# A change to a kernel

A Trainium2 kernel in Tile. Each change is traced through the code before it is run; then its result is given, and at the end why.

## The inputs

From the reference program:

~~~python
D_MODEL = 1024
BATCH = 1
SEQ = 512
DEPTH = 2
DEC_BATCH = 1
DEC_SEQ = 512
PAST_LEN = 128
N_MIXERS = 2
D_INNER = D_MODEL
HEAD_DIM = 64
N_HEADS = D_INNER // HEAD_DIM
DECAY_LORA = max(32, int(round(1.8 * D_MODEL ** 0.5 / 32)) * 32)
ICLR_LORA = max(32, int(round(1.8 * D_MODEL ** 0.5 / 32)) * 32)
N_SHIFT_MIX = 7
LNX_EPS = 64e-5
RMS_EPS = 1e-6
GRID_W = 64
WIN_ROWS = 8
WIN_COLS = 16
Q_COL_BLOCK = 16
KEY_COL_SPAN = Q_COL_BLOCK + WIN_COLS
NEG_INF = -1e30
kernel_name = 'hybrid_rwkv7_natten2d_gated_encoder'
_drawn_inputs = setup_inputs
def setup_inputs(seed: int = 0) -> dict:
    key = jax.random.key(seed)
    ks = jax.random.split(key, 32)
    f32 = jnp.float32
    nrm = lambda kk, shape, scale: jax.random.normal(kk, shape, f32) * scale
    na = (DEPTH + 1) // 2
    nb = DEPTH // 2
    E, D = D_INNER, D_MODEL
    return {
        'x_prompt': nrm(ks[0], (BATCH, SEQ, D), 1.0),
        'x_sample': nrm(ks[1], (DEC_BATCH, DEC_SEQ, D), 1.0),
        'pre_norm_g': 1.0 + nrm(ks[2], (DEPTH, D), 0.05),
        'post_norm_g': 1.0 + nrm(ks[3], (DEPTH, D), 0.05),
        'rk_mu': jax.random.uniform(ks[4], (na, N_SHIFT_MIX, D), f32),
        'rk_w_r': nrm(ks[5], (na, D, E), D ** -0.5),
        'rk_w_k': nrm(ks[6], (na, D, E), D ** -0.5),
        'rk_w_v': nrm(ks[7], (na, D, E), D ** -0.5),
        'rk_w_z': nrm(ks[8], (na, D, E), D ** -0.5),
        'rk_w0': jax.random.uniform(ks[9], (na, 2, E), f32, minval=-6.5, maxval=-1.5),
        'rk_w1': nrm(ks[10], (na, 2, D, DECAY_LORA), D ** -0.5),
        'rk_w2': nrm(ks[11], (na, 2, DECAY_LORA, E), 0.1 * DECAY_LORA ** -0.5),
        'rk_a0': nrm(ks[12], (na, 2, E), 0.1),
        'rk_a1': nrm(ks[13], (na, 2, D, ICLR_LORA), D ** -0.5),
        'rk_a2': nrm(ks[14], (na, 2, ICLR_LORA, E), 0.1 * ICLR_LORA ** -0.5),
        'rk_k_k': 0.85 + nrm(ks[15], (na, E), 0.05),
        'rk_k_a': 1.0 + nrm(ks[16], (na, E), 0.05),
        'rk_r_k': nrm(ks[17], (na, N_HEADS, HEAD_DIM), 0.1),
        'rk_lnx_w': 1.0 + nrm(ks[18], (na, E), 0.05),
        'rk_lnx_b': nrm(ks[19], (na, E), 0.02),
        'rk_w_o': nrm(ks[20], (na, E, D), E ** -0.5),
        'na_w_in': nrm(ks[21], (nb, D, 4 * E), D ** -0.5),
        'na_b_in': nrm(ks[22], (nb, 4 * E), 0.02),
        'na_rpb': nrm(ks[23], (nb, N_HEADS, 2 * WIN_ROWS - 1, 2 * WIN_COLS - 1), 0.1),
        'na_w_o': nrm(ks[24], (nb, E, D), E ** -0.5),
        'na_b_o': nrm(ks[25], (nb, D), 0.02),
    }
def setup_inputs(seed=0):
    import zlib
    import numpy as np
    out = dict(_drawn_inputs(seed))
    spreads = {}
    factors = {'rk_w1': 8.0, 'rk_w2': 8.0}
    for name, (base, spread) in spreads.items():
        noise = np.random.default_rng([zlib.crc32(name.encode()), seed]).standard_normal(out[name].shape)
        drawn = base * np.exp(spread * noise) if base else spread * noise
        out[name] = __import__('jax').numpy.asarray(drawn.astype(out[name].dtype))
    for name, factor in factors.items():
        out[name] = (out[name] * factor).astype(out[name].dtype)
    return out
~~~

## The kernel

This version passes the check below. Parts that the changes do not touch are left out, as marked.

~~~python
from contextlib import ExitStack
import numpy as np
import concourse.bass as bass
import concourse.tile as tile
from concourse import mybir
from concourse._compat import with_exitstack
F32 = mybir.dt.float32
F32R = mybir.dt.float32r
AF = mybir.ActivationFunctionType
ALU = mybir.AluOpType
AX = mybir.AxisListType
PSUM = bass.MemoryType.PSUM
DRAM = bass.MemoryType.DRAM
P = 128
T = 512
D = 1024
KT = D // P
NP = 8
NCH = 8
L = 64
HD = 64
# ... lines 22 to 24 left out
CDEC = 0.5 * float(np.exp(-0.5))
CV = {}
_n = 0
for _name, _w in (
    ("pre0", 8), ("pre1", 8), ("post0", 8), ("post1", 8), ("mu", 56), ("w0", 16), ("a0", 16),
    ("kk", 8), ("ka", 8), ("lnw", 8), ("lnb", 8), ("rk", 8), ("bin", 32), ("bo", 8),
):
    CV[_name] = _n
    _n += _w
# ... lines 34 to 43 stand in the diff
        self.nc = tc.nc
# ... lines 45 to 65 stand in the diff
        return self.dp.tile(list(shape), dt, tag=tag, name=self.name("d" + tag))
    def consts(self):
# ... lines 68 to 78 stand in the diff
        nc.vector.memset(self.ones, 1.0)
        self.eps = cp.tile([P, 2], F32, tag="eps", name="eps")
        nc.vector.memset(self.eps[:, 0:1], RMS_EPS)
        nc.vector.memset(self.eps[:, 1:2], LNX_EPS)
        self.dv = dv = cp.tile([P, 88], F32, tag="dv", name="dv")
        v = lambda n, w, o=0: self.cv[:, CV[n] + o:CV[n] + o + w]
        ts = nc.vector.tensor_scalar
        ts(dv[:, 0:32], v("w0", 32), 0.5, None, op0=ALU.mult)
        ts(dv[:, 32:40], v("ka", 8), 0.5, None, op0=ALU.mult)
        ts(dv[:, 40:48], v("ka", 8), -0.5, 1.0, op0=ALU.mult, op1=ALU.add)
        ts(dv[:, 48:56], v("bin", 8), 0.125, None, op0=ALU.mult)
        ts(dv[:, 56:64], v("bin", 8, 24), 0.5, None, op0=ALU.mult)
        ts(dv[:, 64:72], v("bin", 8, 16), 0.5, None, op0=ALU.mult)
        ts(dv[:, 72:80], v("lnw", 8), 0.5, None, op0=ALU.mult)
        ts(dv[:, 80:88], v("lnb", 8), 0.5, None, op0=ALU.mult)
    def vec(self, n, i):
        return self.cv[:, CV[n] + i:CV[n] + i + 1]
    def split(self, src, tag, bufs, eng=None):
        nc = self.nc
        hi = self.t(tag, [P, T], bufs, F32R)
        lo = self.t(tag, [P, T], bufs, F32R)
        nc.scalar.copy(hi, src)
        (eng or nc.gpsimd).tensor_tensor(lo, src, hi.bitcast(F32), op=ALU.subtract)
        return hi, lo
    def weight(self, src):
        nc = self.nc
        raw = self.t("raw", [P, KT * P], 2)
        nc.sync.dma_start(raw, src)
        hi = self.t("whi", [P, KT * P], 2, F32R)
        lo = self.t("wlo", [P, KT * P], 2, F32R)
# ... lines 109 to 124 stand in the diff
        for x in tiles:
            sq = self.t("sq", [P, T], 2)
            nc.scalar.activation(sq, x, AF.Square)
            if acc is None:
                acc = sq
            else:
                new = self.t("acc", [P, T], 2)
                (eng or nc.gpsimd).tensor_tensor(new, sq, acc, op=ALU.add)
                acc = new
        ps = self.p("pm")
        nc.tensor.matmul(ps, self.ones, acc, start=True, stop=True)
        sd = self.t("sq", [P, T], 2)
        nc.scalar.activation(sd, ps, AF.Sqrt, bias=self.eps[:, 0:1], scale=1.0 / D)
        out = self.t("rstd", [P, T], 1)
        nc.vector.reciprocal(out, sd)
        return out
    def project(self):
        nc = self.nc
        vt, gps, act = nc.vector, nc.gpsimd, nc.scalar
# ... lines 144 to 152 stand in the diff
            nc.sync.dma_start(d, src)
        wl, wm = [], []
        for q2 in range(2):
            raw = self.t("raw", [P, KT * P], 2)
            nc.sync.dma_start(raw.rearrange("p (q c) -> p q c", q=2), self.a["lora1"][2 * q2:2 * q2 + 2].rearrange("q p c -> p q c"))
            rv = raw.rearrange("p (q k c) -> p k q c", q=2, k=KT)
            m = self.t("whi", [P, KT, 2, 64], 2)
            for k in range(KT):
                for q in range(2):
                    vt.tensor_scalar(m[:, k, q], rv[:, k, q], self.vec("mu", 8 * (3 + 2 * q2 + q) + k), None, op0=ALU.mult)
            for src, dst in ((rv, wl), (m, wm)):
                for g in range(2):
                    hi = self.t("act", [P, 4, 2, 64], NACT, F32R)
                    lo = self.t("act", [P, 4, 2, 64], NACT, F32R)
                    sg = src[:, 4 * g:4 * g + 4]
# ... lines 168 to 172 left out
        for s in range(2):
            xs = []
# ... lines 175 to 205 left out
        def lerp(s, j, k):
            t = self.t("tmp", [P, T], 4)
            vt.scalar_tensor_tensor(t, xx[s, k], self.vec("mu", 8 * j + k), xn[s, k], op0=ALU.mult, op1=ALU.add)
            return t
        alt = lambda k: vt if k % 3 == 0 else gps
        xk = [[self.split(lerp(s, 1, k), "act", NACT, alt(k)) for k in range(KT)] for s in range(2)]
        for s in range(2):
            for k in range(KT):
                for kind, j in (("lr", 0), ("lv", 2)):
                    save(kind, s, k, lerp(s, j, k))
                save("lz", s, k, xn[s, k])
        xctx.close()
        def reload(kind, s):
            out = []
            for k in range(KT):
                t = self.t("tmp", [P, T], 4)
                nc.sync.dma_start(t, sp["l" + kind, s, k])
# ... lines 223 to 233 stand in the diff
        def column(kind, p, x, ssp=None):
            w = self.weight(self.a["w_" + kind][p])
# ... lines 236 to 260 stand in the diff
                act.activation(rn, ssp[s], AF.Sqrt)
                vt.tensor_scalar(rn, rn, 1e-12, None, op0=ALU.max)
                vt.reciprocal(rn, rn)
                sp["rn", s] = self.dram(f"rn{s}", [16, T])
                nc.sync.dma_start(sp["rn", s], rn)
        def lora2(p):
            raw = b("w2r", (P, 4 * P))
            nc.sync.dma_start(raw, self.a["lora2"][p])
            w2h = b("w2h", (P, 4, P), 1, F32R)
            w2l = b("w2l", (64, 4, P), 1, F32R)
            rv = raw.rearrange("p (a b) -> p a b", a=4)
            act.copy(w2h, rv)
            vt.tensor_tensor(w2l, rv[0:64], w2h[0:64].bitcast(F32), op=ALU.subtract)
            return w2h, w2l
        def prep(s, p, w2h, w2l):
# ... lines 276 to 280 left out
            kk = rb
            vt.scalar_tensor_tensor(kk, k, self.vec("kk", p), rb, op0=ALU.mult, op1=ALU.mult)
            kps = []
            for d in range(2):
                ths = []
                for q, bias in ((d, 8 * d + p), (2 + d, 16 + 8 * d + p)):
# ... lines 287 to 290 left out
                    th = b(f"th{q // 2}", n=2)
                    act.activation(th, ps, AF.Tanh, scale=0.5, bias=self.dv[:, bias:bias + 1])
                    ths.append(th)
                thw, tha = ths
                u = b("u")
                vt.tensor_scalar(u, thw, 1.0, None, op0=ALU.add)
                cw = thw
                if d == 0:
                    vt.tensor_tensor_scan(cw, self.scan[0], u, 0.0, op0=ALU.mult, op1=ALU.add)
                else:
                    vt.tensor_tensor_scan(cw[:, ::-1], self.scan[1][:, ::-1], u[:, ::-1], 0.0, op0=ALU.mult, op1=ALU.add)
                e1 = b("e1", (P, NCH, L + 1))
                pad = L * d
                gps.memset(e1[:, :, pad:pad + 1], 1.0)
                e1v, e0v = e1[:, :, 1 - d:L + 1 - d], e1[:, :, d:L + d]
# ... lines 306 to 552 stand in the diff
        for p in range(NP):
            w = self.weight(self.a[wname][p])
            for s in range(2):
                ps = self.gemm(w, xs[s])
                t = self.t(tag, [P, T], bufs)
                if bias:
                    nc.scalar.activation(t, ps, AF.Identity, bias=self.vec(bias, p))
                else:
                    nc.scalar.copy(t, ps)
                h[s].append(t)
        for s in range(2):
            rstd = self.rstd(h[s])
            for k in range(KT):
                x = self.t("tmp", [P, T], 3)
# ... lines 567 to 571 left out
    def layer0_out(self):
# ... lines 573 to 575 left out
        with ExitStack() as ctx:
            self.phase(ctx, pg=4, pm=2)
            xs = []
# ... lines 579 to 586 left out
    def attention(self):
        nc = self.nc
        vt, act, gps = nc.vector, nc.scalar, nc.gpsimd
        ctx = self.stack
        self.phase(ctx, pg=3, pt=1, po=1, pm=3)
        rows = lambda k: slice(k * P, (k + 1) * P)
        xs = []
# ... lines 594 to 608 left out
        for p in range(NP):
# ... lines 610 to 613 left out
            for c in range(4):
                w = self.weight(self.a["w_in"][8 * c + p])
                for s in range(2):
                    ps = self.gemm(w, xs[s])
                    if c == 0:
                        q[s] = self.t("q", [P, 4, 8, 16], 2)
                        act.activation(
                            q[s].rearrange("p n r j -> p r n j"), ps.rearrange("p (r n j) -> p r n j", r=8, n=4), AF.Identity,
                            scale=0.125, bias=self.dv[:, 48 + p:49 + p])
# ... lines 623 to 631 left out
                    else:
                        th = self.t("sq", [P, T], 2)
# ... lines 634 to 637 left out
            for s in range(2):
# ... lines 639 to 647 left out
                for n, c0 in enumerate(starts):
                    ty = (0, 1, 1, 2)[n]
                    pt = self.p("pt", (P, 2, 2, P))
                    for h in range(2):
                        hs = slice(64 * h, 64 * h + 64)
# ... lines 653 to 656 left out
                        sb = self.t("sb", [P, 256], 2)
# ... lines 658 to 662 left out
                        vt.tensor_scalar(sb, sb, mx[:, 3:4], None, op0=ALU.mult)
                        for e in range(2):
                            nc.tensor.transpose(pt[:, h, e], sb[:, e * P:(e + 1) * P], self.ident)
                    pts = self.t("pts", [P, 2, 2, P], 2)
                    act.copy(pts, pt)
# ... lines 668 to 671 left out
                                start=(e == 0), stop=(e == 1))
                g = self.t("tmp", [P, T], 3)
                vt.tensor_tensor(
                    g.rearrange("p (r n j) -> p r n j", r=8, n=4), op.rearrange("p n (r j) -> p r n j", r=8),
                    zb[s].rearrange("p (r n j) -> p r n j", r=8, n=4), op=ALU.mult)
# ... lines 677 to 682 stand in the diff
        self.attention()
@with_exitstack
def trunk_kernel(ctx, tc, a):
    Trunk(ctx, tc, a).run()
def _constants():
    c = np.zeros((P, NCC), np.float32)
    p = np.arange(P)
# ... lines 690 to 697 stand in the diff
    for j in range(8):
        ss[p, j, 2 * j + p // 64] = 1.0
    c[:, CC["ssel"]:CC["ssel"] + 128] = ss.reshape(P, 128)
    return c
def _bias_layout(rpb):
    h = rpb.shape[0]
    out = np.full((h, 8, 16, 3, 8, 32), NEG, np.float32)
    r, i, rk, j = np.meshgrid(np.arange(8), np.arange(16), np.arange(8), np.arange(32), indexing="ij")
    for ty, (blk, c0) in enumerate(((0, 0), (1, 8), (3, 32))):
        qc, kc = 16 * blk + i, c0 + j
        ws = np.clip(qc - 8, 0, 48)
        ok = (kc >= ws) & (kc < ws + 16)
        out[:, r[ok], i[ok], ty, rk[ok], j[ok]] = rpb[:, (rk - r + 7)[ok], (kc - qc + 15)[ok]]
    return out.reshape(h, P, 3 * 256)
# ... lines 712 to 714 left out
def _layout(i):
# ... lines 716 to 721 left out
    const = _constants()
# ... lines 723 to 729 left out
        "w_z": _tiles(i["rk_w_z"][0]), "w_o": _tiles(i["rk_w_o"][0]), "w_in": _tiles(i["na_w_in"][0]),
# ... lines 731 to 747 left out
~~~

## The check

Each version is built for the chip and then run in the instruction-level simulator with its race detector on. The run must end, and the outputs must be finite and agree with the reference within bounds. A version can fail by a data race, a semaphore race, a deadlock, NaN or inf, wrong values, a read of memory that it has not written, or a refusal by the build. The simulator fills memory that was never written with NaN and refuses most reads of bytes that still belong to an earlier tile. Tile gives a tile its slot at its first write; tiles of one tag take their slots in the order in which the code first writes them, while other ready work may be reordered; a deadlock over slots is found when the kernel is built.

## Change 1, to the kernel above

~~~diff
--- before.py
+++ after.py
@@ -34,10 +34,11 @@
 NCV = _n
 CC = {}
 _n = 0
-for _name, _w in (("ident", 128), ("i2", 64), ("maskf", 128), ("maskb", 128), ("bones", 128), ("scan", 516), ("ssel", 128)):
+for _name, _w in (("ident", 128), ("i2", 64), ("mstrict", 64), ("mr", 128), ("bones", 128), ("scan", 516), ("ssel", 128), ("mlane", 1024)):
     CC[_name] = _n
     _n += _w
 NCC = _n
+NKEEP = CC["mlane"]
 class Trunk:
     def __init__(self, ctx, tc, a):
         self.tc = tc
@@ -45,21 +46,27 @@
         self.a = a
         self.uid = 0
         self.stack = ctx
+        self.ps = {}
         self.cp = ctx.enter_context(tc.tile_pool(name="const", bufs=1))
         self.dp = ctx.enter_context(tc.tile_pool(name="scratch", bufs=1, space=DRAM))
         self.consts()
     def name(self, s):
         self.uid += 1
         return f"{s}_{self.uid}"
+    def pool(self, ctx, side="left"):
+        self.uid += 1
+        return ctx.enter_context(self.tc.tile_pool(name=f"sb{self.uid}", bufs=1, side=side, reuse_waits="tile"))
+    def banks(self, ctx, **banks):
+        for n, b in banks.items():
+            self.uid += 1
+            self.ps[n] = ctx.enter_context(self.tc.tile_pool(name=f"{n}{self.uid}", bufs=b, space=PSUM, reuse_waits="tile"))
     def phase(self, ctx, **banks):
-        tc = self.tc
-        self.uid += 1
-        self.sb = ctx.enter_context(tc.tile_pool(name=f"sb{self.uid}", bufs=1))
-        self.ps = {
-            n: ctx.enter_context(tc.tile_pool(name=f"{n}{self.uid}", bufs=b, space=PSUM)) for n, b in banks.items()
-        }
+        self.sb = self.pool(ctx)
+        self.banks(ctx, **banks)
     def t(self, tag, shape, bufs=1, dt=F32):
         return self.sb.tile(shape, dt, tag=tag, bufs=bufs, name=self.name(tag))
+    def f(self, tag, shape, bufs=1, dt=F32):
+        return self.front.tile(shape, dt, tag=tag, bufs=bufs, name=self.name(tag))
     def p(self, tag, shape=(P, T)):
         return self.ps[tag].tile(list(shape), F32, tag=tag, name=self.name(tag))
     def dram(self, tag, shape, dt=F32):
@@ -68,11 +75,11 @@
         nc, cp = self.nc, self.cp
         self.cv = cp.tile([P, NCV], F32, tag="cv", name="cv")
         nc.sync.dma_start(self.cv, self.a["vec"])
-        self.cc = cp.tile([P, NCC], F32, tag="cc", name="cc")
-        nc.sync.dma_start(self.cc, self.a["const"])
+        self.cc = cp.tile([P, NKEEP], F32, tag="cc", name="cc")
+        nc.sync.dma_start(self.cc, self.a["const"][:, 0:NKEEP])
         c = lambda n, w: self.cc[:, CC[n]:CC[n] + w]
         self.ident, self.i2, self.bones = c("ident", 128), c("i2", 64), c("bones", 128)
-        self.masks = (c("maskf", 128), c("maskb", 128))
+        self.mstrict, self.mr = c("mstrict", 64), (c("mr", 64), self.cc[:, CC["mr"] + 64:CC["mr"] + 128])
         self.scan = (c("scan", T), self.cc[:, CC["scan"] + 1:CC["scan"] + 1 + T])
         self.ssel = c("ssel", 128).rearrange("p (a b) -> p a b", a=8)
         self.ones = cp.tile([P, P], F32, tag="ones", name="ones")
@@ -109,16 +116,24 @@
         nc.scalar.copy(hi, raw)
         nc.gpsimd.tensor_tensor(lo, raw, hi.bitcast(F32), op=ALU.subtract)
         return hi, lo
-    def gemm(self, w, x):
+    def gemm_steps(self, w, x, tag="pg"):
         nc = self.nc
         hi, lo = w
-        ps = self.p("pg")
+        ps = self.p(tag)
         for k in range(KT):
             s = slice(k * P, (k + 1) * P)
             nc.tensor.matmul(ps, hi[:, s], x[k][0], start=(k == 0), stop=False)
             nc.tensor.matmul(ps, hi[:, s], x[k][1], start=False, stop=False)
             nc.tensor.matmul(ps, lo[:, s], x[k][0], start=False, stop=(k == KT - 1))
+            yield
         return ps
+    def gemm(self, w, x, tag="pg"):
+        g = self.gemm_steps(w, x, tag)
+        while True:
+            try:
+                next(g)
+            except StopIteration as r:
+                return r.value
     def rstd(self, tiles, eng=None):
         nc = self.nc
         acc = None
@@ -144,9 +159,10 @@
         NACT = 36
         sp = self.spill = {}
         ctx = ExitStack()
-        self.phase(ctx, pg=4, pm=4)
+        self.banks(self.mid, pf=1, pm=2)
+        self.phase(ctx, pg=4)
         xctx = ExitStack()
-        xp = xctx.enter_context(self.tc.tile_pool(name="xnxx", bufs=1))
+        xp = self.pool(xctx, "right")
         xt = lambda n: xp.tile([P, T + 2], F32, tag=n, bufs=16, name=self.name(n))
         def save(kind, s, p, src):
             sp[kind, s, p] = d = self.dram(f"{kind}{s}{p}", [P, T])
@@ -223,11 +239,12 @@
                 out.append(self.split(t, "act", NACT, alt(k)))
             return out
         pctx = ExitStack()
-        pp_ = pctx.enter_context(self.tc.tile_pool(name="prep", bufs=1))
+        pp_ = self.pool(pctx, "right")
+        right = [pp_]
         b = lambda tag, shape=(P, T), n=1, dt=F32: pp_.tile(list(shape), dt, tag=tag, bufs=n, name=self.name(tag))
         c3 = lambda t: t.rearrange("p (c t) -> p c t", c=NCH)
         for s in range(2):
-            sp["vt", s] = self.dram(f"vt{s}", [T, D])
+            sp["vt", s] = self.dram(f"vt{s}", [NCH, 4, 2, L, 2, P])
             for pb in range(4):
                 sp["ab", s, pb] = self.dram(f"ab{s}{pb}", [NCH, P, 2, 2, 4 * L])
                 sp["wc", s, pb] = self.dram(f"wc{s}{pb}", [P, 2, 2, NCH])
@@ -236,25 +253,25 @@
             for s in range(2):
                 ps = self.gemm(w, x[s])
                 o = self.t("stage", [P, T], 3)
-                if kind == "z":
-                    th = self.t("sq", [P, T], 2)
-                    act.activation(th, ps, AF.Tanh, scale=0.5)
-                    vt.scalar_tensor_tensor(o, th, 1.0, ps, op0=ALU.add, op1=ALU.mult)
-                else:
-                    act.copy(o, ps)
+                act.copy(o, ps)
                 save(kind, s, p, o)
                 if kind == "k":
                     sq = self.t("sq", [P, T], 2)
                     act.activation(sq, ps, AF.Square, scale=self.vec("kk", p))
                     nc.tensor.matmul(ssp[s], self.ssel[:, p, :], sq, start=(p == 0), stop=(p == NP - 1))
                 if kind == "v":
-                    vp = self.p("pm")
-                    for m in range(4):
-                        nc.tensor.transpose(vp[:, m * P:(m + 1) * P], o[:, m * P:(m + 1) * P], self.ident)
-                    vs = b("vs", n=2)
-                    act.copy(vs, vp)
-                    nc.sync.dma_start(
-                        sp["vt", s][:, p * P:(p + 1) * P].rearrange("(m t) c -> t m c", m=4), vs.rearrange("p (m c) -> p m c", m=4))
+                    vs = right[0].tile([P, 4, 2, P], F32, tag="vs", bufs=2, name=self.name("vs"))
+                    rev = self.t("stage", [P, T], 3)
+                    act.copy(rev, o[:, ::-1])
+                    for d, src in enumerate((o, rev)):
+                        vp = self.p("pm")
+                        for m in range(4):
+                            nc.tensor.transpose(vp[:, m * P:(m + 1) * P], src[:, m * P:(m + 1) * P], self.ident)
+                        act.copy(vs[:, :, d], vp.rearrange("p (m c) -> p m c", m=4))
+                    for j in range(2):
+                        for d in range(2):
+                            nc.sync.dma_start(
+                                sp["vt", s][j::2, p // 2, d, :, p % 2].rearrange("m t c -> t m c"), vs[64 * j:64 * j + 64, :, d])
         def keynorm(ssp):
             for s in range(2):
                 rn = self.t("tmp", [16, T], 4)
@@ -306,247 +323,374 @@
                 act.activation(e1v, c3(cw), AF.Exp, scale=-CDEC)
                 e2 = b("u")
                 act.activation(e2, cw, AF.Exp, scale=CDEC)
-                st = (lambda t: t) if d == 0 else (lambda t: t[:, ::-1])
                 wc = b("wc", (P, NCH), 2)
-                act.copy(st(wc), e1[:, :, L - pad])
+                act.copy(wc if d == 0 else wc[:, ::-1], e1[:, :, L - pad])
                 nc.sync.dma_start(sp["wc", s, p // 2][:, d, p % 2, :], wc)
                 ab = b("ab", (P, NCH, 4, L), 2)
-                abs_ = st(ab)
-                vt.scalar_tensor_tensor(abs_[:, :, 2], c3(kk), -0.5, e0v, op0=ALU.mult, op1=ALU.mult)
-                vt.tensor_tensor(abs_[:, :, 3], c3(r), e1v, op=ALU.mult)
+                def put(slot, fn, *xs):
+                    for par in range(2):
+                        e = (par + d) % 2
+                        if d == 0:
+                            v = [x[:, par::2] for x in xs]
+                        elif slot == 3:
+                            v = [x[:, 7 - par::-2] for x in xs]
+                        else:
+                            v = [x[:, 7 - par::-2, ::-1] for x in xs]
+                        fn(ab[:, par::2, 3 - slot if e else slot], *v)
+                mul = lambda o, x, y: vt.tensor_tensor(o, x, y, op=ALU.mult)
+                put(2, lambda o, x, y: vt.scalar_tensor_tensor(o, x, -0.5, y, op0=ALU.mult, op1=ALU.mult), c3(kk), e0v)
+                put(3, mul, c3(r), e1v)
                 pp = b("pp")
                 vt.tensor_scalar(pp, tha, self.dv[:, 32 + p:33 + p], self.dv[:, 40 + p:41 + p], op0=ALU.mult, op1=ALU.add)
                 kp = b(f"kp{d}")
                 gps.tensor_tensor(kp, pp, k, op=ALU.mult)
-                vt.tensor_tensor(abs_[:, :, 1 - d], c3(kp), c3(e2), op=ALU.mult)
+                put(1, mul, c3(kp), c3(e2))
                 bb = pp
                 vt.scalar_tensor_tensor(bb, tha, 1.0, kk, op0=ALU.add, op1=ALU.mult)
-                vt.tensor_tensor(abs_[:, :, d], c3(bb), c3(e2), op=ALU.mult)
+                put(0, mul, c3(bb), c3(e2))
                 kps.append(kp)
                 nc.sync.dma_start(sp["ab", s, p // 2][:, :, d, p % 2, :].rearrange("c p a -> p c a"), ab.rearrange("p c a t -> p c (a t)"))
             ks = kps[0]
             gps.tensor_tensor(ks, kps[0], kps[1], op=ALU.add)
             vt.scalar_tensor_tensor(ks, ks, self.vec("rk", p), r, op0=ALU.mult, op1=ALU.mult)
             save("ks", s, p, ks)
-        def bonus(s, p):
-            ks, v = b("k"), b("r")
-            nc.sync.dma_start(ks, sp["ks", s, p])
-            nc.sync.dma_start(v, sp["v", s, p])
-            bp = self.p("pm")
-            nc.tensor.matmul(bp, self.bones, ks, start=True, stop=True)
-            bv = b("bv")
-            vt.tensor_tensor(bv, bp, v, op=ALU.mult)
-            save("bv", s, p, bv)
-        ssp = [self.p("pm", (16, T)) for s in range(2)]
+        ssp2 = self.p("pf", (16, 2, T))
+        ssp = [ssp2[:, s] for s in range(2)]
         for p in range(NP):
             column("k", p, xk, ssp)
         keynorm(ssp)
-        todo = []
-        slots = [(kind, p) for kind in "rvz" for p in range(NP)]
-        units = [("prep", s, p) for p in range(NP) for s in range(2)]
+        units = [(s, p) for p in range(NP) for s in range(2)]
         done = 0
-        w2 = None
-        x = None
-        for n, (kind, p) in enumerate(slots):
+        fill = None
+        for n, (kind, p) in enumerate((kind, p) for kind in "rv" for p in range(NP)):
             if p == 0:
                 x = [reload(kind, s) for s in range(2)]
             column(kind, p, x)
-            want = min(16, (n * 16) // 22) if n < 23 else 16
-            want = min(want, 2 * (n + 1) if kind == "r" else 16)
+            want = min(16, 4 * (n + 1) // 3, 2 * (n + 1))
             while done < want:
-                _, us, up = units[done]
-                if us == 0:
-                    w2 = lora2(up)
-                prep(us, up, *w2)
+                s, q = units[done]
+                if s == 0:
+                    w2 = lora2(q)
+                prep(s, q, *w2)
                 done += 1
-            if kind == "z":
-                for s in range(2):
-                    bonus(s, p)
-        pctx.close()
+            if done == 16:
+                if fill is None:
+                    pctx.close()
+                    self.front = self.pool(self.mid, "right")
+                    fill = self.lead()
+                    right[0] = self.front
+                for _ in range(20):
+                    next(fill, None)
+        for _ in fill:
+            pass
         ctx.close()
-    def wkv(self, s, pb):
+    def form(self, s, pb):
         nc, sp = self.nc, self.spill
         vt, gps, act = nc.vector, nc.gpsimd, nc.scalar
-        wc = self.t("wc", [P, 2, 2, NCH], 2)
+        wc = self.f("wc", [P, 2, 2, NCH], 4)
         nc.sync.dma_start(wc, sp["wc", s, pb])
-        vsrc = lambda c: sp["vt", s][L * c:L * c + L, 2 * P * pb:2 * P * pb + 2 * P]
-        R, Tm, Zv = [], [], []
-        Ga = self.t("Ga", [P, 2, NCH, 2, 2, L], self.NGA)
+        G = self.f("G", [P, 2, NCH, 2, 64], 2)
+        self.formed[s, pb] = wc, G
         for i in range(NCH):
-            ab = self.t("ab", [P, 2, 2, 5, L], self.NAB)
-            nc.sync.dma_start(ab[:, :, :, 0:4, :].rearrange("p d g a t -> p (d g) (a t)"), sp["ab", s, pb][i].rearrange("p d g a -> p (d g) a"))
-            vz = self.t("vz", [P, 2, 2, HD], self.NVZ)
-            nc.sync.dma_start(vz[64:128].rearrange("p g h v -> p (g h v)"), vsrc(i))
-            nc.sync.dma_start(vz[0:64].rearrange("p g h v -> p (g h v)"), vsrc(7 - i))
-            gps.tensor_tensor(
-                ab[:, :, :, 4, :].rearrange("p d g t -> p (d g) t"), self.i2.unsqueeze(1).broadcast_to([P, 4, L]),
-                wc.rearrange("p d g i -> p (d g) i")[:, :, i:i + 1].broadcast_to([P, 4, L]), op=ALU.mult)
-            Ri = self.t("R", [P, 2, 2, 2, L], self.NR)
-            Ti = self.t("Tm", [P, 2, 2, 2, L], self.NR)
+            fb = self.f("fb", [P, 2, 2, 2, L], self.NFB)
             for d in range(2):
-                mask = self.masks[d].rearrange("p (a t) -> p a t", a=2)
-                m0, m1 = (mask[:, j:j + 1, :].unsqueeze(1).broadcast_to([P, 2, 2, L]) for j in range(2))
-                fm = self.p("pf", (P, 2, 2, 256))
-                for g in range(2):
-                    for h in range(2):
+                e = (i + d) % 2
+                nc.sync.dma_start(
+                    fb[:, d].rearrange("p g j t -> p (g j) t"),
+                    sp["ab", s, pb][i][:, d].rearrange("p g (j t) -> p (g j) t", j=4)[:, e::2])
+            ps = self.p("pf", (P, 2, T))[:, :, 0:128].rearrange("p h (g t) -> p h g t", g=2)
+            for g in range(2):
+                for hf in range(2):
+                    for d, h in self.TILES:
                         hs = slice(64 * h, 64 * h + 64)
+                        e = (i + d) % 2
+                        q = 64 * e + 32 * hf
+                        rhs = fb[hs, d, g, 1 - e]
+                        if hf:
+                            rhs = rhs.rearrange("p (b t) -> p b t", b=2)[:, ::-1]
                         nc.tensor.matmul(
-                            fm[:, h, g, 0:192], ab[hs, d, g, 0:2].rearrange("p a t -> p (a t)"),
-                            ab[hs, d, g, 2:5].rearrange("p a t -> p (a t)"), start=True, stop=True)
-                gh = lambda t: t.rearrange("p g h t -> p h g t")
-                vt.tensor_tensor(gh(Ga[:, d, i]), fm[:, :, :, 0:L], m0, op=ALU.mult)
-                vt.tensor_tensor(gh(Ri[:, d]), fm[:, :, :, L:2 * L], m1, op=ALU.mult)
-                act.copy(gh(Ti[:, d]), fm[:, :, :, 2 * L:3 * L])
-            R.append(Ri)
-            Tm.append(Ti)
-            ps = self.p("pm", (P, 2, 2, HD))
-            for g in range(2):
-                for h in range(2):
-                    nc.tensor.matmul(ps[0:64, h, g], Ga[64:128, 0, i, g, h, :], vz[64:128, g, h], start=True, stop=True)
-                    nc.tensor.matmul(ps[64:128, h, g], Ga[0:64, 1, i, g, h, :], vz[0:64, g, h], start=True, stop=True)
-            Zi = self.t("Zv", [P, 2, 2, HD], self.NZV)
-            act.copy(Zi, ps)
-            Zv.append(Zi)
-        N = self.t("N", [P, 32, 32], 1)
-        tmp = self.t("etmp", [P, 256], 1)
+                            ps[q:q + 32, h, g], fb[hs, d, g, e, 32 * hf:32 * hf + 32], rhs,
+                            start=True, stop=True, tile_position=(64 * h, q))
+            act.copy(G[:, :, i], ps)
+            yield
+    def inverse(self, s, pb):
+        G = self.formed[s, pb][1]
+        nc = self.nc
+        vt, gps, act = nc.vector, nc.gpsimd, nc.scalar
         NU = 32
-        gv = Ga.rearrange("p d i g h t -> p d (i g h) t")
-        MT = self.t("MT", [P, NU, 2, 32], self.NMT)
-        NA = self.t("NA", [P, NU, 32], 1)
-        ni = lambda q: N[32 * q:32 * q + 32]
-        nj = lambda q: N[32 * q:32 * q + 32].rearrange("p i j -> p j i")
-        for q in range(4):
-            d, hf = q // 2, q % 2
-            src = gv[32 * q:32 * q + 32, d, :, 32 * hf:32 * hf + 32].rearrange("p u t -> p t u")
-            vt.transpose(ni(q) if d == 0 else nj(q), src)
-        el = self.ELIM
+        gv = G.rearrange("p h i g t -> p (h i g) t")
+        N = self.f("N", [P, 32, 32], 1)
+        vt.transpose(N, gv[:, :, 0:32].rearrange("p u t -> p t u"))
+        tmp = self.f("etmp", [P, 256], 1)
         for q in range(1, 31):
             n = 31 - q
             tv = tmp[:, :n * q].rearrange("p (i j) -> p i j", i=n)
-            eng = vt if el else gps
+            eng = vt if self.ELIM[0] <= q < self.ELIM[1] else gps
             eng.tensor_tensor(tv, N[:, q + 1:, q:q + 1].broadcast_to([P, n, q]), N[:, q:q + 1, :q].broadcast_to([P, n, q]), op=ALU.mult)
             eng.tensor_tensor(N[:, q + 1:, :q], tv, N[:, q + 1:, :q], op=ALU.add)
-        gps.memset(N.rearrange("p i j -> p (i j)")[:, 0:1024:33], 1.0)
+            yield
+        Nf = N.rearrange("p i j -> p (i j)")
+        vt.tensor_tensor(Nf, Nf, self.mlane, op=ALU.mult)
+        vt.memset(Nf[:, 0:1024:33], 1.0)
+        yield
+        MT = self.f("MT", [P, NU, 2, 32], 2)
         for q in range(4):
-            d, hf = q // 2, q % 2
-            vt.transpose(MT[32 * q:32 * q + 32, :, hf, :].rearrange("p u i -> p i u"), ni(q) if d == 0 else nj(q))
-        vt.transpose(NA[0:32].rearrange("p u i -> p i u"), nj(0))
-        vt.transpose(NA[96:128].rearrange("p u i -> p i u"), ni(3))
-        gps.memset(MT[32:64, :, 0, :], 0.0)
-        gps.memset(MT[64:96, :, 1, :], 0.0)
-        Q = self.t("Q", [P, NU, 32], 1)
-        for g in range(2):
-            us = slice(16 * g, 16 * g + 16)
-            ps = self.p("pm", (P, 16, 32))
-            for j in range(16):
-                u = 16 * g + j
-                nc.tensor.matmul(ps[32:64, j], gv[0:32, 0, u, 32:64], NA[0:32, u], start=True, stop=True, tile_position=(0, 32))
-                nc.tensor.matmul(ps[64:96, j], gv[96:128, 1, u, 0:32], NA[96:128, u], start=True, stop=True, tile_position=(96, 64))
-            act.copy(Q[32:64, us], ps[32:64])
-            act.copy(Q[64:96, us], ps[64:96])
-        for g in range(2):
-            us = slice(16 * g, 16 * g + 16)
-            ps = self.p("pm", (P, 16, 32))
-            for j in range(16):
-                u = 16 * g + j
-                nc.tensor.matmul(ps[0:32, j], Q[32:64, u], MT[32:64, u, 1], start=True, stop=True, tile_position=(32, 0))
-                nc.tensor.matmul(ps[96:128, j], Q[64:96, u], MT[64:96, u, 0], start=True, stop=True, tile_position=(64, 96))
-            act.copy(MT[0:32, us, 1], ps[0:32])
-            act.copy(MT[96:128, us, 0], ps[96:128])
-        y = self.t("y", [P, 4, 2, 2, HD], self.NY)
-        S = None
+            vt.transpose(MT[32 * q:32 * q + 32, :, q % 2, :].rearrange("p u i -> p i u"), N[32 * q:32 * q + 32])
+            if q % 2:
+                gps.memset(MT[32 * q:32 * q + 32, :, 0, :], 0.0)
+            yield
+        NA = self.f("NA", [P, NU, 32], 1)
+        vt.transpose(NA.rearrange("p u j -> p j u"), N.rearrange("p i j -> p j i"))
+        yield
+        Q = self.f("Q", [P, NU, 32], 1)
+        for step in range(2):
+            for j0 in (0, 16):
+                us = slice(j0, j0 + 16)
+                ps = self.p("pm", (P, 16, 32))
+                for j in range(16):
+                    for h in range(2):
+                        x, y = slice(64 * h, 64 * h + 32), slice(64 * h + 32, 64 * h + 64)
+                        u = j0 + j
+                        if step == 0:
+                            nc.tensor.matmul(ps[y, j], gv[x, u, 32:64], NA[x, u], start=True, stop=True, tile_position=(64 * h, 64 * h + 32))
+                        else:
+                            nc.tensor.matmul(ps[x, j], Q[y, u], MT[y, u, 1], start=True, stop=True, tile_position=(64 * h + 32, 64 * h))
+                for h in range(2):
+                    if step == 0:
+                        y = slice(64 * h + 32, 64 * h + 64)
+                        act.copy(Q[y, us], ps[y])
+                    else:
+                        x = slice(64 * h, 64 * h + 32)
+                        act.copy(MT[x, us, 1], ps[x])
+                yield
+        self.formed[s, pb] = self.formed[s, pb][0], MT
+    def lead(self):
+        self.mlane = self.f("mlane", [P, 1024])
+        self.nc.sync.dma_start(self.mlane, self.a["const"][:, NKEEP:NCC])
+        self.formed = {}
+        yield from self.form(*self.todo[0])
+        a = self.inverse(*self.todo[0])
+        b = self.form(*self.todo[1]) if len(self.todo) > 1 else iter(())
+        for _ in a:
+            next(b, None)
+            yield
+        yield from b
+    def intra(self, s, pb, i, wc):
+        nc, sp = self.nc, self.spill
+        vt, gps, act = nc.vector, nc.gpsimd, nc.scalar
+        half = lambda h: slice(64 * h, 64 * h + 64)
+        gh = [(g, h) for g in range(2) for h in range(2)]
+        last = i == NCH - 1
+        e = [i % 2, 1 - i % 2]
+        ab = self.t("ab", [P, 2, 2, 5, L], self.NAB)
+        X = self.t("X", [P, 2, 2, 2, HD], self.NX)
+        for d in range(2):
+            nc.sync.dma_start(ab[:, d, :, e[d]:e[d] + 4].rearrange("p g a t -> p g (a t)"), sp["ab", s, pb][i][:, d])
+            nc.sync.dma_start(
+                X[half(1 - e[d]), d].rearrange("p g h v -> p (g h v)"), sp["vt", s][i, pb, d].rearrange("t g c -> t (g c)"))
+            if not last:
+                gps.tensor_tensor(
+                    ab[:, d, :, 4 - 4 * e[d]], self.i2.unsqueeze(1).broadcast_to([P, 2, L]),
+                    wc[:, d, :, i:i + 1].broadcast_to([P, 2, L]), op=ALU.mult)
+        R, Tm = [], []
+        AK = self.t("AK", [P, 2, 2, L], self.NR)
+        for d in range(2):
+            fm = self.p("pf", (P, 2, T))
+            f = fm[:, :, 0:256].rearrange("p h (g c) -> p h g c", g=2)
+            c0 = L * e[d]
+            for g, h in gh:
+                lhs = ab[half(h), d, g, 3 * e[d]:3 * e[d] + 2].rearrange("p a t -> p (a t)")
+                j = 3 - 3 * e[d]
+                if last:
+                    nc.tensor.matmul(f[:, h, g, c0:c0 + L], lhs, ab[half(h), d, g, 3 - 2 * e[d]], start=True, stop=True)
+                else:
+                    nc.tensor.matmul(f[:, h, g], lhs, ab[half(h), d, g, j:j + 2].rearrange("p a t -> p (a t)"), start=True, stop=True)
+            if d == 0:
+                ak = fm[:, :, 256:384].rearrange("p h (g t) -> p h g t", g=2)
+                for g in range(2):
+                    for dd, h in self.TILES:
+                        o = e[dd]
+                        nc.tensor.matmul(
+                            ak[half(1 - o), h, g], ab[half(h), dd, g, 1 + 2 * o], ab[half(h), dd, g, 2],
+                            start=True, stop=True)
+                vt.tensor_tensor(AK, ak, self.mstrict.unsqueeze(1).unsqueeze(1).broadcast_to([P, 2, 2, L]), op=ALU.mult)
+            Rd = self.t("R", [P, 2, 2, L], 2 * self.NR)
+            vt.tensor_tensor(Rd, f[:, :, :, c0:c0 + L], self.mr[d].unsqueeze(1).unsqueeze(1).broadcast_to([P, 2, 2, L]), op=ALU.mult)
+            R.append(Rd)
+            if not last:
+                Td = self.t("Tm", [P, 2, 2, L], 2 * self.NR)
+                act.copy(Td, f[:, :, :, L - c0:2 * L - c0])
+                Tm.append(Td)
+        return ab, X, R, Tm, AK
+    def chain(self, s, pb, y):
+        nc, sp = self.nc, self.spill
+        vt, gps, act = nc.vector, nc.gpsimd, nc.scalar
+        wc, MT = self.formed.pop((s, pb))
+        half = lambda h: slice(64 * h, 64 * h + 64)
+        mt = MT.rearrange("p (h i g) a t -> p h i g (a t)", h=2, i=NCH)
+        gh = [(g, h) for g in range(2) for h in range(2)]
+        S = WS = None
+        nxt = self.intra(s, pb, 0, wc)
         for i in range(NCH):
-            ar = self.t("ar", [P, 2, 2, 2, L], self.NAR)
-            nc.sync.dma_start(
-                ar.rearrange("p d g a t -> p (d g) (a t)"), sp["ab", s, pb][i][:, :, :, 2 * L:4 * L].rearrange("p d g a -> p (d g) a"))
-            X = self.t("X", [P, 2, 2, 2, HD], self.NX)
-            nc.sync.dma_start(X[64:128, 0].rearrange("p g h v -> p (g h v)"), vsrc(i))
-            nc.sync.dma_start(X[0:64, 1].rearrange("p g h v -> p (g h v)"), vsrc(7 - i))
-            ch = self.p("pc", (P, 2, T))
-            if i == 0:
-                Z = Zv[0]
-            else:
-                for g in range(2):
-                    for d in range(2):
-                        for h in range(2):
-                            hs = slice(64 * h, 64 * h + 64)
-                            nc.tensor.matmul(
-                                ch[64 * d:64 * d + 64, h, 64 * g:64 * g + 64], ar[hs, d, g, 0], S[hs, g, d], start=True, stop=True)
-                Z = self.t("Z", [P, 2, 2, HD], 2)
-                vt.tensor_tensor(Z, ch[:, :, 0:128].rearrange("p h (g v) -> p h g v", g=2), Zv[i], op=ALU.add)
-            uo = ch[:, 0, 128:384].rearrange("p (g h v) -> p g h v", g=2, h=2)
-            for g in range(2):
+            first, last = i == 0, i == NCH - 1
+            e = [i % 2, 1 - i % 2]
+            ab, X, R, Tm, AK = nxt
+            zy = [self.p("zy", (P, 2, 2, HD)) for d in range(2)]
+            if not first:
+                for d in range(2):
+                    for g in range(2):
+                        lhs = ab[:, d, g, 2 - e[d]:4 - e[d]]
+                        nc.tensor.matmul(
+                            zy[d][:, g].rearrange("p h v -> p (h v)"), lhs.rearrange("p a t -> p (a t)"),
+                            S[:, d, g].rearrange("p h v -> p (h v)"), start=(g == 0), stop=False)
+            for g, h in gh:
+                for d in range(2):
+                    nc.tensor.matmul(
+                        zy[d][half(e[d]), g, h], AK[half(1 - e[d]), h, g], X[half(1 - e[d]), d, g, h],
+                        start=(first and g == h == 0), stop=(g == h == 1))
+            yield
+            Z = self.t("Z", [P, 2, 2, HD], 2)
+            act.copy(Z[half(e[0])], zy[0][half(e[0])])
+            vt.tensor_copy(Z[half(e[1])], zy[1][half(e[1])])
+            us = self.p("us", (P, 2, 4, HD))
+            u = us[:, 0].rearrange("p (g h) v -> p g h v", g=2)
+            for g, h in gh:
+                for d in range(2):
+                    r = half(e[d])
+                    nc.tensor.matmul(u[r, g, h], mt[r, h, i, g], Z[r, g, h], start=True, stop=True)
+            yield
+            act.copy(X[half(e[0]), 0], u[half(e[0])])
+            vt.tensor_copy(X[half(e[1]), 1], u[half(e[1])])
+            if not last:
+                so = us[:, 1].rearrange("p (d g) v -> p d g v", d=2)
+                for d in range(2):
+                    for g, h in gh:
+                        nc.tensor.matmul(so[half(h), d, g], Tm[d][:, h, g], X[:, d, g, h], start=True, stop=True)
+                Sn = self.Sb[self.nS % len(self.Sb)]
+                self.nS += 1
                 for h in range(2):
-                    for d in range(2):
-                        ds = slice(64 * d, 64 * d + 64)
-                        nc.tensor.matmul(uo[ds, g, h], MT[ds, 4 * i + 2 * g + h].rearrange("p a i -> p (a i)"), Z[ds, h, g], start=True, stop=True)
-            act.copy(X[0:64, 0], uo[0:64])
-            vt.tensor_copy(X[64:128, 1], uo[64:128])
-            if i < NCH - 1:
-                so = ch[:, 1, 128:384].rearrange("p (g d v) -> p g d v", g=2, d=2)
-                for g in range(2):
-                    for d in range(2):
-                        for h in range(2):
-                            nc.tensor.matmul(so[64 * h:64 * h + 64, g, d], Tm[i][:, d, g, h], X[:, d, g, h], start=True, stop=True)
-                Sn = self.t("S", [P, 2, 2, HD], 3)
-                if i == 0:
-                    vt.tensor_copy(Sn, so)
+                    if not first:
+                        vt.tensor_tensor(Sn[half(h), :, :, h], so[half(h)], WS[half(h), :, :, h], op=ALU.add)
+                    elif h:
+                        vt.tensor_copy(Sn[half(h), :, :, h], so[half(h)])
+                    else:
+                        act.copy(Sn[half(h), :, :, h], so[half(h)])
+                if i < NCH - 2:
+                    WS = self.t("WS", [P, 2, 2, 2, HD], 2)
+                    for h in range(2):
+                        q4 = lambda t: t[half(h), :, :, h].rearrange("p d g v -> p (d g) v")
+                        wcn = wc.rearrange("p d g i -> p (d g) i")[half(h), :, i + 1:i + 2].broadcast_to([HD, 4, HD])
+                        gps.tensor_tensor(q4(WS), q4(Sn), wcn, op=ALU.mult)
+                nxt = self.intra(s, pb, i + 1, wc)
+                yield
+            for g, h in gh:
+                for d in range(2):
+                    nc.tensor.matmul(
+                        zy[d][half(1 - e[d]), g, h], R[d][:, h, g], X[:, d, g, h],
+                        start=(first and g == h == 0), stop=(g == h == 1))
+            for d in range(2):
+                r = half(1 - e[d])
+                yi = y[r, min(i, 7 - i)]
+                if i < 4:
+                    act.copy(yi, zy[d][r])
                 else:
-                    for g in range(2):
-                        for d in range(2):
-                            vt.scalar_tensor_tensor(Sn[:, g, d], S[:, g, d], wc[:, d, g, i:i + 1], so[:, g, d], op0=ALU.mult, op1=ALU.add)
-            yp = self.p("py", (P, 2, T))
-            for h in range(2):
-                hs = slice(64 * h, 64 * h + 64)
-                for g in range(2):
-                    o = [yp[64 * ((i + d) % 2):64 * ((i + d) % 2) + 64, h, 64 * g:64 * g + 64] for d in range(2)]
-                    for d in range(2):
-                        nc.tensor.matmul(o[d], R[i][:, d, g, h], X[:, d, g, h], start=True, stop=(i == 0))
-                    if i:
-                        for d in range(2):
-                            nc.tensor.matmul(o[d], ar[hs, d, g, 1], S[hs, g, d], start=False, stop=True)
-            yo = yp[:, :, 0:128].rearrange("p h (g v) -> p h g v", g=2)
-            yi = y[:, min(i, 7 - i)].rearrange("p g h v -> p h g v")
-            if i < 4:
-                act.copy(yi, yo)
-            else:
-                vt.tensor_tensor(yi, yo, yi, op=ALU.add)
-            S = Sn
+                    vt.tensor_tensor(yi, zy[d][r], yi, op=ALU.add)
+            yield
+            if not last:
+                S = Sn
+    def gate(self, s, p, x, out):
+        nc = self.nc
+        ps = yield from self.gemm_steps(self.weight(self.a["w_z"][p]), x, "pm")
+        th = self.t("sq", [P, T], 1)
+        nc.scalar.activation(th, ps, AF.Tanh, scale=0.5)
+        o = self.t("sz", [P, T], 3)
+        nc.vector.scalar_tensor_tensor(o, th, 1.0, ps, op0=ALU.add, op1=ALU.mult)
+        out.append(o)
+    def finish(self, s, pb, y, sz):
+        nc, sp = self.nc, self.spill
+        vt, gps, act = nc.vector, nc.gpsimd, nc.scalar
         yv = y.rearrange("p i g h v -> p (i g h) v")
         st = self.t("st", [P, 4, 16], 2)
         bc = lambda t: t.unsqueeze(2).broadcast_to([P, 16, HD])
         vt.tensor_reduce(st[:, 0], yv, axis=AX.X, op=ALU.add)
+        yield
         vt.tensor_scalar(st[:, 1], st[:, 0], -1.0 / HD, None, op0=ALU.mult)
         vt.tensor_tensor(yv, yv, bc(st[:, 1]), op=ALU.add)
+        yield
         ysq = self.t("ysq", [P, 16, HD], 1)
         act.activation(ysq, yv, AF.Square)
+        yield
         vt.tensor_reduce(st[:, 2], ysq, axis=AX.X, op=ALU.add)
         act.activation(st[:, 3], st[:, 2], AF.Sqrt, scale=1.0 / HD, bias=self.eps[:, 1:2])
         vt.reciprocal(st[:, 3], st[:, 3])
+        yield
         vt.tensor_tensor(yv, yv, bc(st[:, 3]), op=ALU.mult)
+        yield
         for g in range(2):
             p = 2 * pb + g
             yt = self.p("pm", (P, NCH, L))
             for i in range(4):
-                c0, c1 = (i, 7 - i) if i % 2 == 0 else (7 - i, i)
+                c0, c1 = (7 - i, i) if i % 2 == 0 else (i, 7 - i)
                 o = yt[:, c0:c1 + 1:c1 - c0] if c1 > c0 else yt[:, c0::c1 - c0][:, 0:2]
                 nc.tensor.transpose(o, y[:, i, g].rearrange("p h v -> p (h v)"), self.ident)
-            bv = self.t("bv", [P, T], 2)
-            nc.sync.dma_start(bv, sp["bv", s, p])
-            sz = self.t("sz", [P, T], 2)
-            nc.sync.dma_start(sz, sp["z", s, p])
+            yield
+            ks, bv = self.t("ks", [P, T], 1), self.t("bv", [P, T], 2)
+            nc.sync.dma_start(ks, sp["ks", s, p])
+            nc.sync.dma_start(bv, sp["v", s, p])
+            bp = self.p("pm")
+            nc.tensor.matmul(bp, self.bones, ks, start=True, stop=True)
+            vt.tensor_tensor(bv, bp, bv, op=ALU.mult)
             ytf = yt.rearrange("p c t -> p (c t)")
             vt.scalar_tensor_tensor(bv, ytf, self.dv[:, 72 + p:73 + p], bv, op0=ALU.mult, op1=ALU.add)
-            vt.scalar_tensor_tensor(bv, bv, self.dv[:, 80 + p:81 + p], sz, op0=ALU.add, op1=ALU.mult)
+            vt.scalar_tensor_tensor(bv, bv, self.dv[:, 80 + p:81 + p], sz[g], op0=ALU.add, op1=ALU.mult)
             sp["y", s, p] = o = self.dram(f"y{s}{p}", [P, T])
             nc.sync.dma_start(o, bv)
-    NX, NGA, NAB, NAR, NR, NZV, NMT, NY, NVZ = 4, 2, 3, 4, 14, 16, 2, 2, 3
-    ELIM = 0
-    def scan_phase(self, todo=None):
+            yield
+    NAB, NFB, NX, NR, NY = 4, 3, 4, 2, 2
+    ELIM = (12, 20)
+    TILES = ((0, 0), (1, 1), (0, 1), (1, 0))
+    def scan_phase(self):
+        nc, todo = self.nc, self.todo
+        nul = iter(())
+        def both(*gs):
+            for g in gs:
+                yield from g
         with ExitStack() as ctx:
-            self.phase(ctx, pf=1, pc=1, py=1, pm=2)
-            for s, pb in todo or [(s, pb) for s in range(2) for pb in range(4)]:
-                self.wkv(s, pb)
+            self.phase(ctx, zy=3, us=1)
+            self.Sb = [self.t(f"Sb{j}", [P, 2, 2, 2, HD]) for j in range(3)]
+            self.nS = 0
+            for t in self.Sb:
+                nc.gpsimd.memset(t, 0.0)
+            sx, prev = None, nul
+            for n, (s, pb) in enumerate(todo):
+                if s != sx:
+                    xz, sx = [], s
+                    for k in range(KT):
+                        t = self.t("ks", [P, T], 1)
+                        nc.sync.dma_start(t, self.spill["lz", s, k])
+                        xz.append(self.split(t, "act", 16))
+                y = self.t("y", [P, 4, 2, 2, HD], self.NY)
+                sz = []
+                fill = [
+                    (self.inverse(*todo[n + 1]) if n + 1 < len(todo) else nul, 41, 0.0, 0.95),
+                    (self.form(*todo[n + 2]) if n + 2 < len(todo) else nul, 8, 0.05, 0.95),
+                    (both(*(self.gate(s, 2 * pb + g, xz, sz) for g in range(2))), 18, 0.0, 1.0),
+                    (prev, 10, 0.1, 0.8),
+                ]
+                done = [0] * len(fill)
+                for j, _ in enumerate(self.chain(s, pb, y)):
+                    for m, (g, units, a, b) in enumerate(fill):
+                        want = units * ((j + 1) / 31 - a) / (b - a)
+                        while done[m] < min(units, want):
+                            next(g, None)
+                            done[m] += 1
+                for g, *_ in fill:
+                    for _ in g:
+                        pass
+                prev = self.finish(s, pb, y, sz)
+            for _ in prev:
+                pass
+        self.mid.close()
     def outproj(self, xs, wname, bias, post, src, sink, tag, bufs):
         nc = self.nc
         h = {0: [], 1: []}
@@ -677,6 +821,8 @@
                 os_[s].append(self.split(g, "oo", 32))
         self.outproj(os_, "w_ao", "bo", "post1", lambda s, k: self.x1[s, k], lambda s, k: self.a["y"][s][rows(k), :], "act", 32)
     def run(self):
+        self.todo = [(s, pb) for s in range(2) for pb in range(4)]
+        self.mid = ExitStack()
         self.project()
         self.scan_phase()
         self.layer0_out()
@@ -690,8 +836,9 @@
     c[:, CC["ident"]:CC["ident"] + 128] = np.eye(P)
     c[:, CC["i2"]:CC["i2"] + 64] = np.tile(np.eye(64), (2, 1))
     s, t = (p % 64)[:, None], np.arange(64)[None, :]
-    c[:, CC["maskf"]:CC["maskf"] + 128] = np.concatenate([t > s, t >= s], axis=1)
-    c[:, CC["maskb"]:CC["maskb"] + 128] = np.concatenate([t < s, t <= s], axis=1)
+    c[:, CC["mstrict"]:CC["mstrict"] + 64] = t > s
+    c[:, CC["mr"]:CC["mr"] + 128] = np.concatenate([t >= s, 63 - t >= s], axis=1)
+    c[:, CC["mlane"]:CC["mlane"] + 1024] = np.tril(np.ones((32, 32)), -1).reshape(1, 1024)
     c[:, CC["bones"]:CC["bones"] + 128] = 0.5 * ((p[:, None] // 64) == (p[None, :] // 64))
     c[:, CC["scan"]:CC["scan"] + 516] = (np.arange(516) % 64 != 0)[None, :]
     ss = np.zeros((P, 8, 16), np.float32)
~~~

### Trace

**1. Hunks in order.**
- `CC`: `maskf/maskb` become `mstrict`, `mr`, `mlane` (1024); `cc` holds `0:NKEEP`.
- `pool`/`banks`: pools gain `side`, `reuse_waits="tile"`; `self.ps` persists; `f` allocates from `self.front`.
- `gemm_steps`: generator with a PSUM tag.
- `project`: `pf=1, pm=2` on `self.mid`, `pg=4`; `xp`, `pp_` on the right.
- `vt` scratch reshaped `[NCH,4,2,L,2,P]`; `column` drops `z`, writes forward and reversed V.
- `prep`: `put` permutes `ab` slots by parity; `bonus` removed; `ssp` moves into one `pf` tile.
- `lead`, `form`, `inverse`, `intra`, `chain`, `gate`, `finish` replace `wkv`; `zy=3`, `us=1`, `Sb0..2`.
- `run`, `_constants`.

**2. PSUM banks.** `pf` is `(P,2,T)` f32, 4 KiB, 2 banks; `us` is 512 f32, 1 bank. `project`: 2+2+4 = 8. `scan_phase`: 2+2+3+1 = 8. `self.mid.close()` frees four before `layer0_out` takes 6. Every phase fits.

**3. `ssp`.** `ssp2[:, s]` lies at 2 KiB·s, one bank per group, so each `start=(p == 0)` clears only its own bits. `keynorm` reads both before `form` takes the `pf` slot.

**4. Schedule in `project`.** `want` runs 1, 2, 4, 5, 6, 8, 9, 10 for n = 0..7, never above 2(n+1), so column `r` of the needed p is saved. It reaches 16 at n = 11, where `pctx` closes. `vs` comes from `pp_` for n = 8..11 and from `front` for n = 12..15. `lead` yields 8 + 40 steps; 5×20 calls drain it. `form` reads `sp["ab"]`, all written by then.

**5. Count in `inverse`.** Yields: 30+1+4+1+4 = 40 against `units` 41; the extra `next(g, None)` does nothing. `chain` yields 7×4+3 = 31, matching `/ 31`.

**6. Is the unmasked `G` safe?** In `form`, `q = 64*e + 32*hf` with e both 0 and 1 covers all four quadrants for each h, g, so `act.copy(G[:, :, i], ps)` reads written bytes. Row tiles h = 0, 1 sit in separate banks of `pf`. With `hf` set, the block reversal puts the diagonal block in columns 0:32. After the transpose, `N[lane, t, s]` needs t > s. Elimination step q reads `N[:, q+1:, q]` and `N[:, q, :q]` and writes `N[:, q+1:, :q]`: strictly lower entries only. The upper entries grow as a ratio of exponentials over 64 steps, bounded by exp(CDEC·2·64) = exp(38.8), finite in f32, so the `mlane` product yields 0, not NaN. The same bound holds for `AK` and `Rd`.

**7. Slot map.** e = 0: DRAM slots are b, k, a, r. e = 1 (`3 - slot`): r, a, k, b. `form` takes `[:, e::2]`: (b, a) or (a, b); lhs index e is b, rhs index 1−e is a in both. In `intra`, e = 1 loads SBUF slots 1..4 = r, a, k, b with the diagonal at 0: lhs 3:5 = (k, b), rhs 0:2 = (diag, r), `c0 = 64` picks r. `X` has V on half 0 and U on half 1, matching (k, b). For e = 0: lhs (b, k), rhs (r, diag), U on half 0. `ak` uses slot `1+2o` = k and slot 2 = a in both. With `last`, slot `3-2e` is r and the unwritten diagonal and `Tm` half are not read.

**8. Time direction.** For d = 1, a, b, k and V (`rev`) are reversed inside the chunk, r is not. So `mstrict` serves both directions and `mr[1]` is `63 - t >= s`. The output chunk: d = 0 lands on half 1−i%2, chunk i. With i' = min(i, 7−i) even, half 0 holds chunk 7−i', which `c0, c1 = (7 - i, i)` matches. At i = 7, d = 0 writes half 0 of `y[:, 0]`, where i = 0, d = 1 left chunk 7. Consistent.

**9. `zy` accumulation, i > 0.** The first matmul spans 128 partitions with start and clears the bank; g = 1 overwrites its columns 128:256. `AK` and `R` matmuls then add on their halves. `S` is block-diagonal: `Sb` is zeroed by memset and only `Sn[half(h), :, :, h]` is written. For i = 0 each half opens with its own start on its own quadrants. A flag `stop` on the `AK` group precedes further adds only on the other half.

**10. Row tiles in `zy`.** The Trainium skill, "PSUM — Partial Sum Buffer", states that different row tiles may not write one bank at once. In `zy[d]` the `AK` matmuls use rows half(1−e) and, for i > 0, follow a full-array matmul, a different tiling mode; across d they use different tiles. No two 64-row tiles share a bank here.

**11. Row tiles in `us`.** `nc.tensor.matmul(u[r, g, h], mt[r, h, i, g], Z[r, g, h])` alternates d, so rows 0:64 and 64:128 write back to back into one bank, on different partition halves. Does the passing code settle it? Its `uo[ds, g, h]` has the same form, as do its `Q` matmuls. Independently, that skill page says the measured collision is per bank × quadrant, and the halves are quadrants 0–1 against 2–3. The `Q` and `MT` steps likewise write disjoint quadrants. In `ak`, same-bank pairs share h and hence row tile.

**12. Two engines on `us`.** `act.copy(X[half(e[0]), 0], u[...])` and `vt.tensor_copy` read different quadrants of one tile, and Tile orders same-bank pairs. `so` is written after both reads in the code, in the same bank of the same tile, so Tile orders it behind them too.

**13. Slot lifetimes.** `zy`: step i+1 takes one free slot and waits for zy0 of step i, whose readers precede it in code. `pm` has 2 slots: `gate` holds one across eight yields; `inverse` releases each tile inside one step. `finish` writes `yt`, yields, then takes `bp` and reads `yt` only after `bp`. Can `gate`, `yt` and `bp` need three slots? `prev` step 6 writes `yt`; step 7 takes `bp`. Want for `prev` is 10·(f−0.1)/0.7: step 6 runs once it exceeds 5, at j+1 = 14; step 7 at j+1 = 17.

**14. Following `pm`.** `gate` want is 18·f. Calls 1–8 are gate 0's k steps; call 9 ends gate 0 (Tanh, `sz`) and writes gate 1's k = 0. Call 9 needs 18(j+1)/31 > 8, so j+1 = 14, and runs before `prev` in that trip. Order of `pm` writes: gate 1 tile A (j+1 = 14), `yt` (14), `bp` (17). A is released only at call 17, j+1 = 28. Slots are granted in write order: A and `yt` hold both. `bp` waits for a release. `yt` needs `bv`, which needs `bp`. A can still finish if its remaining matmuls are reordered ahead, and Tile reorders ready work; later k steps are not first writes. A's release needs `th` (`sq`) and a new `sz`.

**15. `sz`, 3 slots.** At n = 1 the holders are n = 0's two tiles plus gate 0's new one, written at j+1 = 14. Gate 1's `o` is the fourth and waits for old `sz[0]`, read by `scalar_tensor_tensor(bv, bv, ..., sz[g])`, which follows `bp`. So `bp` waits on A, A's last read writes `sz` and waits on old `sz[0]`, which waits on `bp`; `yt` also waits on `bp`. Neither `pm` slot can free. At n = 0 `prev` is empty, so the cycle first closes at n = 1.

**16. Remaining.** SBUF totals need `NACT`-phase tiles in lines left out, so no sum is formed. `WS` off-diagonal blocks are never read. `y`, `wc` (4), `G`, `MT` (2) have enough slots.

**17. Forecast.** Data flow, masks and accumulation flags trace clean. The cycle of steps 14–15 among `pm` (A, `yt`, `bp`) and `sz` follows from the slot counts, the order of first writes and the last reads, and holds on every schedule. The build should report it as a deadlock before any simulation.

Verdict before the run: it deadlocks (chance of passing: 10 in 100).

### Result

The version deadlocked.

~~~text
DeadlockException: Deadlock detected!
Tile ks_1503_7007 (needed by I-7009, InstDMACopy from kernel.py::638) is waiting for a slot of tag 'ks' of pool 'sb1209' (bufs=1); all of that tag's slots are held by ks_1482_6862.
Tile bv_1643_8032 (needed by I-8034, InstDMACopy from kernel.py::639) is waiting for a slot of tag 'bv' of pool 'sb1209' (bufs=2); all of that tag's slots are held by bv_1483_6863, bv_1504_7008.
Tile pm_1484_6866 (needed by I-6867, InstMatmult from kernel.py::641) is waiting for a slot of tag 'pm' of pool 'pm2' (bufs=2); all of that tag's slots are held by pm_1466_6746, pm_1467_6750.
Tile wc_1911_9878 (needed by I-9879, InstDMACopy from kernel.py::391) is waiting for a slot of tag 'wc' of pool 'sb1094' (bufs=4); all of that tag's slots are held by wc_1259_5196, wc_1407_6323, wc_1567_7492, wc_1727_8661.
Tile whi_1722_8639 (needed by I-8641, InstTensorCopy from kernel.py::116) is waiting for a slot of tag 'whi' of pool 'sb1209' (bufs=2); all of that tag's slots are held by whi_1562_7470, whi_1624_7911.
Tile sz_1541_7339 (needed by I-7340, InstTensorScalarPtr from kernel.py::607) is waiting for a slot of tag 'sz' of pool 'sb1209' (bufs=3); all of that tag's slots are held by sz_1312_5601, sz_1381_6170, sz_1462_6738.
Tile raw_1905_9854 (needed by I-9855, InstDMACopy from kernel.py::113) is waiting for a slot of tag 'raw' of pool 'sb1209' (bufs=2); all of that tag's slots are held by raw_1721_8637, raw_1783_9078.
Tile X_1630_7940 (needed by I-7942, InstDMACopy from kernel.py::489) is waiting for a slot of tag 'X' of pool 'sb1209' (bufs=4); all of that tag's slots are held by X_1549_7416, X_1573_7535, X_1590_7665, X_1607_7794.
Tile ab_1649_8076 (needed by I-8080, InstTensorTensor from kernel.py::492) is waiting for a slot of tag 'ab' of pool 'sb1209' (bufs=4); all of that tag's slots are held by ab_1572_7534, ab_1589_7664, ab_1606_7793, ab_1629_7939.
[cut]
~~~

## Trying a fix

Steps 14 and 15 found it: `pm_1484` is `bp`, waiting behind A (`pm_1466`) and `yt` (`pm_1467`); `sz_1541` is A's output, waiting behind `sz_1312`, `sz_1381` (n = 0) and `sz_1462`. The three-slot `sz` set it off: with A and `yt` holding both `pm` slots, the old pair cannot be read before `bp`, so A's output needs a fourth.

~~~diff
--- before.py
+++ after.py
@@ -604,5 +604,5 @@
         th = self.t("sq", [P, T], 1)
         nc.scalar.activation(th, ps, AF.Tanh, scale=0.5)
-        o = self.t("sz", [P, T], 3)
+        o = self.t("sz", [P, T], 4)
         nc.vector.scalar_tensor_tensor(o, th, 1.0, ps, op0=ALU.add, op1=ALU.mult)
         out.append(o)
~~~

With four slots, gate 1 writes its `sz` without waiting for `finish`, A frees its `pm` slot, and `bp` then releases `yt`. Each later pair takes slots that the preceding `finish` has drained. The slot adds 2 KiB; printed tiles of constants, `front` and the scan sum to about 204 KiB per partition, below the roughly 208 KiB usable. Space is therefore tight, and the simulation may still show a value fault or race that the deadlock hid. Chance of passing: 79 in 100.

The patched version passed the check.

The run confirms that a fourth `sz` slot by itself breaks the cycle, and that no second fault behind it fails this check; the patched version was not run on a chip. The patch cures the fault for the check and adds no order. It gives up 2 KiB per partition and no part of the change. Forming `bp` and `bv` before `yt` in `finish` is another place to mend, untested here.

## Why change 1 failed

The rule comes from the checker's terms: tiles of one tag are first written in code order, and a slot frees only after its tile's last use. A cycle of such waits, here through two tags, stops the build even though other ready work may be reordered.

The kernel before the change formed `bp` in `bonus` and loaded `sz` from DRAM, so the read that frees `yt` needed no `pm` tile first written after it.

On a chip. The build stops while the instructions are being ordered, so no program exists and nothing reaches a chip.

The trace in hindsight. Steps 13 to 15 decided it; their values 14, 17 and 28 of `j+1` recount correctly.

Step 5 is false in "the extra `next(g, None)` does nothing": after 40 yields, call 41 runs `self.formed[s, pb] = self.formed[s, pb][0], MT`.

Step 4's "column `r` of the needed p is saved" rests on left-out loads in `prep`. Step 16 formed no SBUF sum; the patched version, with one more `sz` slot, builds. Step 11 extends a same-quadrant measurement to row tiles on different quadrants, while the PSUM page also quotes a whole-bank rule; the patched version's simulator pass leaves that open.

To carry over. When generators are interleaved and share a pool tag, list each tag's first writes in merged code order and count the tiles held across a `yield`. Where a tile needs a slot while all are held, follow each holder's last reader, through other tags too, to see whether it depends on the waiting tile.
